# A change to a kernel

A Trainium2 kernel in Tile. Each change is traced through the code before it is run; then its result is given, and at the end why.

## The inputs

From the reference program:

~~~python
D_MODEL = 1024
BATCH = 1
SEQ = 256
DEPTH = 1
CHUNK = 64
Q_BLOCK = 128
ATT_WIDTH = D_MODEL // 2
ATT_HEAD_DIM = 64
ATT_HEADS = ATT_WIDTH // (2 * ATT_HEAD_DIM)
LRU_WIDTH = D_MODEL - ATT_WIDTH
LRU_BLOCKS = 8
LRU_BLOCK_DIM = LRU_WIDTH // LRU_BLOCKS
LRU_C = 8.0
CONV_WIDTH = 4
IN_COLS = 3 * ATT_WIDTH + 2 * LRU_WIDTH
N_EXPERTS = 32
TOP_K = 4
D_EXPERT = D_MODEL
SWIGLU_LIMIT = 7.0
SWIGLU_ALPHA = 1.702
EXPERT_BLOCK = 256
ALPHA = (2.0 * DEPTH) ** 0.25
BETA = (8.0 * DEPTH) ** -0.25
LN_EPS = 1e-5
SUBLN_EPS = 1e-5
kernel_name = "hybrid_diffattn_rglru_moe_deepnorm"
~~~

The reference program's inputs, by name, type and shape:

~~~text
x: float32 [1, 256, 1024]
ln0_g: float32 [1024]
ln0_b: float32 [1024]
w_in: float32 [1, 1024, 2560]
conv_w: float32 [1, 4, 512]
conv_b: float32 [1, 512]
w_rg_a: float32 [1, 8, 64, 64]
b_rg_a: float32 [1, 8, 64]
w_rg_x: float32 [1, 8, 64, 64]
b_rg_x: float32 [1, 8, 64]
lru_lambda: float32 [1, 512]
lam_q1: float32 [1, 64]
lam_k1: float32 [1, 64]
lam_q2: float32 [1, 64]
lam_k2: float32 [1, 64]
subln_g: float32 [1, 128]
w_out: float32 [1, 1024, 1024]
ln1_g: float32 [1, 1024]
ln1_b: float32 [1, 1024]
w_router: float32 [1, 1024, 32]
b_router: float32 [1, 32]
w_gu: float32 [1, 32, 1024, 2048]
b_gu: float32 [1, 32, 2048]
w_down: float32 [1, 32, 1024, 1024]
b_down: float32 [1, 32, 1024]
ln2_g: float32 [1, 1024]
ln2_b: float32 [1, 1024]
~~~

## The kernel

This version passes the check below. Parts that the changes do not touch are left out, as marked.

~~~python
import math
from contextlib import ExitStack
import concourse.bass as bass
import concourse.tile as tile
from concourse import mybir
from concourse._compat import with_exitstack
from concourse.masks import make_identity
F32 = mybir.dt.float32
F32R = mybir.dt.float32r
I32 = mybir.dt.int32
AF = mybir.ActivationFunctionType
OP = mybir.AluOpType
AX = mybir.AxisListType
ENG = mybir.EngineType
P = 128
D = 1024
T = 256
NT = T // P
KT = D // P
H = 4
NE = 32
CAP = 64
OCAP = 32
ALPHA = 2.0 ** 0.25
EPS = 1e-5
LAM_INIT = 0.8 - 0.6 * math.exp(-0.0)
BIG = 1e30
BIGGEST = 3.4028234663852886e38
NW1 = 6
NW2 = 3
NW3 = 1
LATE = 12
# ... lines 33 to 39 stand in the diff
TKW = dict(schedule_with_timeline_sim=True)
GROUPS = [[e, e + 1] for e in range(0, NE, 2)]
@with_exitstack
def trunk(ctx, tc, x, ln0_g, ln0_b, w_in, conv_w, conv_b, w_rg_a, b_rg_a, w_rg_x, b_rg_x,
          lru_lambda, lam_q1, lam_k1, lam_q2, lam_k2, subln_g, w_out, ln1_g, ln1_b,
          w_router, b_router, w_gu, b_gu, w_down, b_down, ln2_g, ln2_b, out, dbg=None, nexp=NE):
    nc = tc.nc
    ctx.enter_context(tc.manual_schedule(engines={ENG.PE, ENG.SP}))
    V, A, PE, G, SP = nc.vector, nc.scalar, nc.tensor, nc.gpsimd, nc.sync
    PSUM = bass.MemoryType.PSUM
    def show(name, ap):
        if dbg and name in dbg:
            nc.gpsimd.dma_start(dbg[name], ap)
    keep = ctx.enter_context(tc.tile_pool(name="keep", bufs=1))
    wpool = ctx.enter_context(tc.tile_pool(name="wpool", bufs=NW1))
    sb, sa, sr = ExitStack(), ExitStack(), ExitStack()
    pb = sb.enter_context(tc.tile_pool(name="pb", bufs=1, side="right"))
    pr = sr.enter_context(tc.tile_pool(name="pr", bufs=1, side="right"))
    pa = sa.enter_context(tc.tile_pool(name="pa", bufs=1))
    s1p, s2p = ExitStack(), ExitStack()
    psp = s1p.enter_context(tc.tile_pool(name="psp", bufs=4, space=PSUM, side="right"))
    pss = s2p.enter_context(tc.tile_pool(name="pss", bufs=2, space=PSUM))
    wpool2 = []
    def f32(ap):
        return ap.bitcast(F32)
    def ps1(name):
        return psp.tile([P, 512], F32, tag="ps", name=name)
    def ps2(name):
        return pss.tile([P, 2, 512], F32, tag="sc", name=name)
    acc = [keep.tile([P, D], F32, name=f"acc{t}") for t in range(NT)]
    def kunit(t, name, shape=(P, D)):
        return keep.tile(list(shape), F32, tag=f"K{t}", name=name)
    def unit(tag, name, shape=(P, 4, T), dtype=F32):
        return pa.tile(list(shape), dtype, tag=tag, name=name)
# ... lines 74 to 82 left out
    def load_out(c):
        w = wtile(f"wout{c}").rearrange("p (j n) -> p j n", j=4)
        SP.dma_start(w, w_out[0][c * 512:(c + 1) * 512, :].rearrange("(j p) n -> p j n", p=P))
        return w
    tmps = [pa.tile([P, 2, T], F32, tag="s", bufs=SB, name=f"xn{k2}") for k2 in range(SB)]
    wg = unit("W", "wg", (P, 2, 4, P))
    kT = unit("U1", "kT")
    qT = unit("U3", "qT")
    xl = unit("U2", "xl", (P, 4, T + 3))
    xc = unit("U4", "xc")
    xo = unit("xo", "xo", (P, KT, T), F32R)
    lnb = [unit("A", "g0b", (P, D)), unit("B", "b0b", (P, D))]
# ... lines 95 to 104 stand in the diff
    for t in range(NT):
        for n in range(2):
            SP.dma_start(xt[t][:, n * 512:(n + 1) * 512], xf[:, t, n * 512:(n + 1) * 512])
    for i, r in enumerate((ln0_g, ln0_b)):
        SP.dma_start(rows_d[8 * i:8 * i + 8, :], r.rearrange("(k c) -> k c", c=P))
    win, wout = {}, {}
    win[0] = load_in(0, 4)
    win[1] = load_in(1, 2)
    for i, l in enumerate((lam_q1, lam_k1, lam_q2, lam_k2)):
        SP.dma_start(lamr[:, i, :], l)
    win[3] = load_in(3, 2)
    SP.dma_start(rows_c[0:16, :], conv_w[0].rearrange("w (b c) -> (w b) c", c=P))
    SP.dma_start(rows_c[16:20, :], conv_b.rearrange("o (b c) -> (o b) c", c=P))
    SP.dma_start(rows_c[20:24, :], b_rg_a[0].rearrange("(b two) d -> b (two d)", two=2))
    SP.dma_start(rows_c[24:28, :], b_rg_x[0].rearrange("(b two) d -> b (two d)", two=2))
    SP.dma_start(rows_c[28:32, :], lru_lambda.rearrange("o (b c) -> (o b) c", c=P))
    G.memset(wg, 0.0)
    for i, w in enumerate((w_rg_a, w_rg_x)):
        s = w[0].rearrange("(b two) c d -> two c b d", two=2)
        for g in range(2):
# ... lines 125 to 132 stand in the diff
    wout[0] = load_out(0)
    wr = pb.tile([P, KT, NE], F32, name="wr")
# ... lines 135 to 172 stand in the diff
    zero_t = keep.tile([P, 1], F32, name="zero_t")
    V.memset(zero_t, 0.0)
    A.activation(warm, eps_t, AF.Sqrt)
    ones = keep.tile([P, P], F32, name="ones")
    G.memset(ones, 1.0)
    G.iota(distm[:, 0:128], pattern=[[-1, 128]], base=0, channel_multiplier=1,
           allow_small_or_imprecise_dtypes=True)
    G.iota(distm[:, 128:384], pattern=[[-1, 256]], base=128, channel_multiplier=1,
           allow_small_or_imprecise_dtypes=True)
    before = pb.tile([P, P], F32, name="before")
    G.memset(before, 1.0)
    G.affine_select(out=before, in_=before, pattern=[[1, P]], compare_op=OP.is_gt, fill=0.0,
                    base=0, channel_multiplier=-1)
# ... lines 186 to 196 stand in the diff
        V.reciprocal(rs, rs)
        return mv, rs
    def split(hi, src, lo, eng=None, act=True):
        if act:
            A.activation(hi, src, AF.Copy)
        else:
            V.tensor_copy(hi, src)
        return (eng or V).tensor_sub(lo, src, f32(hi))
    def bcast_row(ps, rows, j, start=True, stop=True):
        PE.matmul(ps, ident[:16, j:j + 1].to_broadcast([16, P]), rows, start=start, stop=stop, skip_group_check=True)
# ... lines 207 to 217 left out
        (G if jp in LOP[c] else V).tensor_sub(lo, win[c][:, 2 * jp:2 * jp + 2], f32(hi))
    def split_in(c):
        last = None
        for jp in range(4):
# ... lines 222 to 224 left out
            if jp not in LOP[c]:
                last = i
        return last
    def split_out(c):
        for j in range(4):
            if (c, j) == (1, 3):
                hi = pr.tile([P, 1024], F32R, tag="hi", bufs=4, name="hio1_3")
                lo = keep.tile([P, D], F32R, tag="K1", name="loo1_3")
            else:
                hi, lo = pieces(f"o{c}_{j}")
            split(hi, wout[c][:, j], lo, G if j in LOP[5 + c] else V)
# ... lines 236 to 244 stand in the diff
    V.memset(f32(hold[:, 0:1]), 0.0)
    xh = pr.tile([P, KT, T], F32R, tag="xh", name="xh")
    pst = [psp.tile([P, 2, T], F32, tag="ps", name=f"xT{k2}") for k2 in range(4)]
    st0 = [pa.tile([P, 2, 6], F32, tag="st", bufs=2, name=f"st0_{t}") for t in range(NT)]
    def stats(t, h):
        V.bn_stats(st0[t][:, h], xt[t][:, h * 512:(h + 1) * 512])
    def rows_n(t, mv, rs):
        V.tensor_scalar(xt[t], xt[t], mv[:, 0:1], rs, op0=OP.subtract, op1=OP.mult)
        for k in range(KT):
            PE.transpose(pst[k // 2][:, k % 2, t * P:(t + 1) * P], xt[t][:, k * P:(k + 1) * P], ident)
# ... lines 255 to 273 left out
    with tc.manual_schedule(engines={ENG.DVE, ENG.Activation}):
# ... lines 275 to 281 left out
        mv1, rs1 = ln_var(st0[1], "ln0_1", pa)
# ... lines 283 to 310 left out
    def proj(c, ps, ks, ms=(0, 1, 2, 3)):
# ... lines 312 to 317 left out
        return [psp.tile([P, 2, T], F32, tag="ps", name=f"pj{c}_{h}") for h in range(2)]
# ... lines 319 to 321 left out
    ps = pj(0)
    proj(0, ps, range(KT))
    for h in range(2):
        A.activation(qT[:, 2 * h:2 * h + 2], ps[h], AF.Copy, scale=0.125)
    lo1 = split_in(1)
    ps = pj(1)
    proj(1, ps, range(KT))
    for h in range(2):
        A.activation(kT[:, 2 * h:2 * h + 2], ps[h], AF.Copy)
    with tc.issue_after(lo1.ins):
        for t in range(NT):
            for n in range(2):
                ns = slice(n * 512, (n + 1) * 512)
                V.tensor_mul(acc[t][:, ns], xt[t][:, ns], lnb[0][:, ns])
                V.tensor_add(acc[t][:, ns], acc[t][:, ns], lnb[1][:, ns])
    for t in range(NT):
        show(f"xn{t}", acc[t])
    show("qT", qT)
    show("kT", kT)
    lams = pa.tile([1, 2], F32, name="lams")
    lam1 = pa.tile([1, 1], F32, name="lam1")
    lam = pa.tile([P, 1], F32, name="lam")
    with tc.issue_after(ln_xo.ins):
        V.tensor_mul(lam2, lamr[:, 0::2, :], lamr[:, 1::2, :])
    V.tensor_reduce(lams, lam2, axis=AX.X, op=OP.add)
    A.activation(lams, lams, AF.Exp)
    V.tensor_sub(lam1, lams[:, 0:1], lams[:, 1:2])
    V.tensor_scalar(lam1, lam1, LAM_INIT, None, op0=OP.add)
    ps = ps2("ps_lam")[:, 0]
    PE.matmul(ps[:, 0:1], ones[0:1, :], lam1, start=True, stop=True)
    V.tensor_copy(lam, ps[:, 0:1])
    V.scalar_tensor_tensor(distm, distm, -1.0, distm, op0=OP.mult, op1=OP.max)
# ... lines 354 to 357 left out
    def scores(h):
# ... lines 359 to 372 left out
        for qt in range(NT):
            for m in range(2):
                sm["exp"] = A.activation(s[:, m, cols[qt]], s[:, m, cols[qt]], AF.Exp, bias=mx[:, qt, m:m + 1],
                                         scale=1.0, accum_out=zs[:, qt, m:m + 1])
# ... lines 377 to 394 left out
    proj(3, xps, range(5, 8))
    for h in range(2):
        A.activation(xl[:, 2 * h:2 * h + 2, 3:], xps[h], AF.Copy)
    split_in(2)
    for b in range(4):
        V.tensor_scalar(xc[:, b], xl[:, b, 3:3 + T], pc[:, 3, b:b + 1], pc[:, 4, b:b + 1], op0=OP.mult, op1=OP.add)
        for w in range(3):
            V.scalar_tensor_tensor(xc[:, b], xl[:, b, w:w + T], pc[:, w, b:b + 1], xc[:, b],
                                   op0=OP.mult, op1=OP.add)
    show("xc", xc)
    csp = pa.tile([P, 4], F32, name="csp")
    e1 = pa.tile([P, 4], F32, name="e1")
    s1 = pa.tile([P, 4], F32, name="s1")
    z1 = pa.tile([P, 4], F32, name="z1")
    h1 = pa.tile([P, 4], F32, name="h1")
    ncsp = pa.tile([P, 4], F32, name="ncsp")
    V.scalar_tensor_tensor(e1, pc[:, 7], -1.0, pc[:, 7], op0=OP.mult, op1=OP.max)
    A.activation(e1, e1, AF.Exp, scale=-1.0)
    G.tensor_scalar(s1, e1, 2.0, None, op0=OP.add)
    V.reciprocal(s1, s1)
    G.tensor_mul(s1, s1, e1)
    G.tensor_mul(z1, s1, s1)
# ... lines 417 to 421 left out
    G.tensor_scalar(h1, h1, 2.0, None, op0=OP.mult)
    G.tensor_scalar(csp, pc[:, 7], -1.0, 0.0, op0=OP.mult, op1=OP.max)
    G.tensor_add(csp, csp, h1)
    G.tensor_scalar(ncsp, csp, 8.0, None, op0=OP.mult)
# ... lines 426 to 437 left out
        ps = ps1(f"aT{h}")
# ... lines 439 to 450 left out
    for which, dst, bi in ((0, r_t, 5), (1, i_t, 6)):
        for h in range(2):
            ps = psp.tile([P, 2, T], F32, tag="ps", name=f"gate{which}_{h}")
# ... lines 454 to 463 left out
    th = kunit(0, "th", (P, 4, T))
    a2 = kunit(1, "a2", (P, 4, T))
    V.tensor_mul(i_t, i_t, xc)
    with tc.issue_after(sig.ins):
        for b in range(4):
            A.activation(th[:, b], r_t[:, b], AF.Tanh, scale=ncsp[:, b:b + 1])
        for b in range(4):
# ... lines 471 to 476 stand in the diff
    gb1 = keep.tile([P, 2, KT], F32, name="gb1")
    ps = ps1("gb1_ps")
    small_transpose(gsub, row_s, ps, 1)
    V.tensor_scalar(gsub, gsub, 1.0 - LAM_INIT, None, op0=OP.mult)
    small_transpose(gb1.rearrange("p r k -> p (r k)"), rows_1, ps1("gb1_ps"), 16)
    on = unit("U2", "on", (P, NT, H, P))
    ms = pa.tile([P, NT, H], F32, name="ms")
# ... lines 484 to 510 left out
    atto = pa.tile([P, 4, T], F32R, tag="atto", name="atto")
# ... lines 512 to 521 left out
    rec = unit("U4", "rec")
# ... lines 523 to 527 left out
    gl = kunit(1, "gl", (P, 4, T))
    rech = unit("A", "rech", dtype=F32R)
    reco = unit("B", "reco", dtype=F32R)
    with tc.issue_after(msq.ins):
        for h in range(2):
            hs = slice(2 * h, 2 * h + 2)
            A.activation(gl[:, hs], gps[h], AF.Gelu_apprx_tanh)
            V.tensor_mul(rec[:, hs], rec[:, hs], gl[:, hs])
            split(rech[:, hs], rec[:, hs], reco[:, hs])
    show("rec", rec)
    split_out(1)
    ps = ps2("cw_ps")[:, 0]
    PE.matmul(ps[:, :2 * NE], ones, wsum, start=True, stop=False, skip_group_check=True)
    PE.matmul(ps[:, NE:2 * NE], ones[0:1, :], br, start=False, stop=True, skip_group_check=True)
    V.tensor_copy(cwb, ps[:, :2 * NE].rearrange("p (a b) -> p a b", a=2))
    mix = [[ps1(f"mix{t}_{n}") for n in range(2)] for t in range(NT)]
    def out_mm(t, n, h, o, hl, first, last):
        ts, ns = slice(t * P, (t + 1) * P), slice(n * 512, (n + 1) * 512)
        for i, (a, b) in enumerate(((h[:, ts], hl[0][:, ns]), (o[:, ts], hl[0][:, ns]), (h[:, ts], hl[1][:, ns]))):
            PE.matmul(mix[t][n], a, b, start=first and i == 0, stop=last and i == 2)
    for j in range(4):
        for t in range(NT):
            for n in range(2):
                out_mm(t, n, atth[:, j], atto[:, j], halves[5, j], j == 0, False)
    def out_rec(t, n, js=range(4)):
        for j in js:
# ... lines 554 to 570 stand in the diff
    n1 = [kunit(t, f"n1_{t}") for t in range(NT)]
    rT = pr.tile([P, KT, T], F32, tag="xh", name="rT")
    sel = keep.tile([P, NT, NE], F32, name="sel")
    gate = keep.tile([P, NT, NE], F32, name="gate")
    posm = keep.tile([P, NT, NE], F32, name="posm")
    st1 = [pb.tile([P, 2, 6], F32, tag="st", bufs=2, name=f"st1_{t}") for t in range(NT)]
    def residual(t, n):
        ns = slice(n * 512, (n + 1) * 512)
        V.scalar_tensor_tensor(acc[t][:, ns], acc[t][:, ns], ALPHA, mix[t][n], op0=OP.mult, op1=OP.add)
        V.bn_stats(st1[t][:, n], acc[t][:, ns])
    def rows_t(t, n):
        ps = ps2(f"rT{t}_{n}")[:, 0] if t == 0 else ps1(f"rT{t}_{n}")
        for j in range(4):
            k = n * 4 + j
            PE.transpose(ps[:, j * P:(j + 1) * P], acc[t][:, k * P:(k + 1) * P], ident)
        return A.activation(rT[:, n * 4:n * 4 + 4, t * P:(t + 1) * P], ps.rearrange("p (j n) -> p j n", j=4), AF.Copy)
    def logits(t, ps, ks=range(KT)):
        for k in ks:
# ... lines 589 to 601 stand in the diff
        V.max(m, l[:, :NE])
        V.tensor_scalar(r[:, 0:1], m[:, 0:1], -1.0, None, op0=OP.mult)
# ... lines 604 to 611 stand in the diff
    out_rec(0, 1)
    residual(0, 1)
    mv0, rs0 = ln_finish(st1[0], "ln1_0", pb)
    out_rec(1, 0)
    residual(1, 0)
    rows_t(0, 0)
    rows_t(0, 1)
    out_rec(1, 1, range(2))
    lg = [ps1("lg0")[:, :NE]]
# ... lines 621 to 623 left out
    mv1, rs1 = ln_finish(st1[1], "ln1_1", pb)
    rows_t(1, 0)
    s2p.close()
    open_pgu()
    begin_gu(0, CAP, (0,))
    evac = rows_t(1, 1)
    lg.append(ps1("lg1")[:, :NE])
    logits(1, lg[1])
# ... lines 632 to 665 stand in the diff
    for _ in range(NW1 - NPRE + NW2):
        load_chunk()
    s1p.close()
    sr.close()
    sb.close()
    loop = ExitStack()
    wpool2.append(ctx.enter_context(tc.tile_pool(name="wpool9", bufs=NW3, reuse_waits="tile")))
    for _ in range(NW3):
        load_chunk()
    wk = loop.enter_context(tc.tile_pool(name="wk", bufs=2, side="right", reuse_waits="tile"))
    pdn = loop.enter_context(tc.tile_pool(name="pdn", bufs=1, space=PSUM, reuse_waits="tile", side="right"))
# ... lines 677 to 693 stand in the diff
            for t in range(NT):
# ... lines 695 to 701 stand in the diff
            else:
                A.activation(o, s, AF.Identity, bias=b, scale=g)
# ... lines 704 to 710 stand in the diff
        order += [(k, b) for b in range(nb) for k in range(KT - 2, KT)]
        for i, (k, b) in enumerate(order):
            if i == 3 * nb and mid:
# ... lines 714 to 720 stand in the diff
    def swiglu(e, ps, b, g):
        ns = slice(b * 256, (b + 1) * 256)
        l = wk.tile([P, 256], F32, tag="l", name=f"l{e}")
        s = wk.tile([P, 256], F32, tag="sg", name=f"sg{e}")
        V.tensor_scalar(g[:, ns], ps[b][:, 0::2], 7.0, None, op0=OP.min)
        A.activation(s, g[:, ns], AF.Sigmoid, scale=1.702)
        V.tensor_scalar(l, ps[b][:, 1::2], 7.0, -7.0, op0=OP.min, op1=OP.max)
        V.scalar_tensor_tensor(l, l, 1.0, g[:, ns], op0=OP.add, op1=OP.mult)
        V.tensor_mul(g[:, ns], l, s)
    def act_t(e, g, b, at):
        ps = mc(f"actT_ps{e}")
        for c in range(2):
# ... lines 733 to 795 stand in the diff
            with tc.If(cv > CAP + OCAP, preferred_fallthrough_block=False):
                f(e, 1, aof)
                f(e, 2, aof)
                with tc.If(cv > CAP + 3 * OCAP, preferred_fallthrough_block=False):
                    for i in range(3, NOF):
                        f(e, i, aof)
    def value(ap):
        return nc.values_load(ap, engines=[ENG.PE, ENG.DVE, ENG.Activation], min_val=0, max_val=T)
    aof = wk.tile([P, NOF, 2, P], F32, bufs=1, name="aof")
    def overflow(e):
# ... lines 806 to 813 stand in the diff
        if i < len(GROUPS):
            es = GROUPS[i]
            if i not in xgs:
                xgs[i] = gather(es, CAP, posm[:, :, es[0]:es[-1] + 1], eng, "g", 2)
            gather_mm(*xgs[i], half)
    def start_acc(n):
        ns = slice(n * 512, (n + 1) * 512)
        bd = wk.tile([NE, 512], F32, tag="bd", bufs=1, name=f"bd{n}")
        A.dma_start(bd, b_down[0][:, ns])
        gT = wk.tile([NE, T], F32, tag="gT", bufs=1, name=f"gT{n}")
        rows = wk.tile([16, P], F32, tag="rows", bufs=1, name=f"rows{n}")
        G.tensor_scalar(rows, rows_1, ALPHA, None, op0=OP.mult)
        ps = mc(f"gT{n}")
        for t in range(NT):
            PE.transpose(ps[:NE, t * P:(t + 1) * P], gate[:, t], ident)
        V.tensor_copy(gT, ps[:NE, :T])
        pg = mc(f"g1_{n}")
        for k in range(4):
            bcast_row(pg[:, k * P:(k + 1) * P], rows, 4 * n + k, k == 0)
        for t in range(NT):
            tmp = gtile(f"x{n}_{t}")
            ab = mc(f"ab{n}_{t}")
            V.tensor_mul(tmp, n1[t][:, ns], pg)
            PE.matmul(ab, gT[:, t * P:(t + 1) * P], bd, start=True, stop=False, skip_group_check=True)
            for k in range(4):
                bcast_row(ab[:, k * P:(k + 1) * P], rows, KT + 4 * n + k, False)
# ... lines 840 to 887 stand in the diff
_OUTS = [((1, 256, 1024), 'float32')]
def kernel(**inputs):
    import numpy as _np
    import concourse.bacc as _bacc
    import concourse.tile as _tile
    from concourse import mybir as _mybir
# ... lines 894 to 896 left out
    for name in _INS:
        a = _np.ascontiguousarray(inputs[name])
        arrays[f"in_{name}_dram"] = a
        args.append(nc.dram_tensor(f"in_{name}_dram", a.shape, _mybir.dt.from_np(a.dtype), kind="ExternalInput").ap())
    for i, (shape, dtype) in enumerate(_OUTS):
        dt = _mybir.dt.from_np(_np.dtype(dtype))
        args.append(nc.dram_tensor(f"out_{i}_dram", shape, dt, kind="ExternalOutput").ap())
# ... lines 904 to 907 left out
~~~

## The check

Each version is built for the chip and then run in the instruction-level simulator with its race detector on. The run must end, and the outputs must be finite and agree with the reference within bounds. A version can fail by a data race, a semaphore race, a deadlock, NaN or inf, wrong values, a read of memory that it has not written, or a refusal by the build. The simulator fills memory that was never written with NaN and refuses most reads of bytes that still belong to an earlier tile. Tile gives a tile its slot at its first write; tiles of one tag take their slots in the order in which the code first writes them, while other ready work may be reordered; a deadlock over slots is found when the kernel is built. The race detector takes semaphore waits and drains, with what follows from them, as order. Queue order serves between TensorE's matmuls and transposes, except in the row-tile case below; on another engine it does not order a compute instruction's write after an earlier compute instruction's read, whatever the distance. It also counts as data races, when nothing orders them, two engines on one PSUM bank and 32-partition quadrant, reads included; two matmuls from different row tiles of one tiling mode into one bank and quadrant; and two Pool instructions in which different Q7 cores both read or both write the same 16 partitions, the cores being counted from each operand's start partition. A wait on an engine's compute instruction covers its earlier compute instructions. Most reads of SBUF or PSUM bytes last written under another tensor's name are refused, padding included.

## Change 1, to the kernel above

~~~diff
--- before.py
+++ after.py
@@ -33,7 +33,7 @@
 NPRE = 4
 SLOTS = (0, 0, 0, 0, 1, 0, 2, 0, 3, 4)
 NOF = (T - CAP) // OCAP
-WARM = (9, 0)
+WARM = (9, 0, 2, 2)
 SB = 4
 LOP = ((0, 2, 3), (1, 3), (1, 3), (0, 1, 3), (0, 1, 2, 3), (0, 2), (1,))
 RING = 1024
@@ -95,10 +95,9 @@
     distm = pa.tile([P, 384], F32, name="distm")
     lamt = pa.tile([1, 6, 64], F32, name="lamt")
     lamr, lam2 = lamt[:, 0:4], lamt[:, 4:6]
-    rows_d = pa.tile([16, P], F32, name="rows_d")
-    rows_c = pa.tile([32, P], F32, name="rows_c")
+    rows_d = pa.tile([16, P], F32, tag="rows", name="rows_d")
+    rows_c = pa.tile([32, P], F32, tag="rows", name="rows_c")
     rows_1 = keep.tile([16, P], F32, name="rows_1")
-    rows_2 = keep.tile([16, P], F32, name="rows_2")
     row_s = pa.tile([1, P], F32, name="row_s")
     xf = x.rearrange("b (t p) d -> p (b t) d", p=P)
     xt = [kunit(t, f"x{t}") for t in range(NT)]
@@ -125,8 +124,6 @@
             SP.dma_start(wg[g * 64:(g + 1) * 64, i, :, g * 64:(g + 1) * 64], s[g])
     for i, r in enumerate((ln1_g, ln1_b)):
         SP.dma_start(rows_1[8 * i:8 * i + 8, :], r[0].rearrange("(k c) -> k c", c=P))
-    for i, r in enumerate((ln2_g, ln2_b)):
-        SP.dma_start(rows_2[8 * i:8 * i + 8, :], r[0].rearrange("(k c) -> k c", c=P))
     SP.dma_start(row_s, subln_g)
     win[2] = load_in(2, 2)
     win[4] = load_in(4, 2)
@@ -135,38 +132,40 @@
     SP.dma_start(wr, w_router[0].rearrange("(j p) e -> p j e", p=P))
     br = pb.tile([1, NE], F32, name="br")
     SP.dma_start(br, b_router)
-    bgu = keep.tile([P, 512], F32, name="bgu")
+    bgu = pa.tile([P, 512], F32, tag="atto", name="bgu")
+    bgs = [keep.tile([P, 512], F32R, name=f"bgu{i}") for i in range(2)]
     for q in range(4):
         SP.dma_start(bgu[q * 32:(q + 1) * 32, :], b_gu[0][:, q * 512:(q + 1) * 512])
     wout[1] = load_out(1)
     nchunk = [0]
     W = {}
+    seq = [(e, c) for e in range(nexp - 2) for c in range(6)]
+    seq += [(nexp - 2 + i // 4, i % 4) for i in range(8)] + [(e, c) for e in (nexp - 2, nexp - 1) for c in (4, 5)]
     def load_chunk():
         i = nchunk[0]
         nchunk[0] += 1
-        e, c = divmod(i, 6)
-        if e >= nexp:
+        if i >= len(seq):
             return
+        e, c = seq[i]
         w = wtile(f"we{e}_{c}", SLOTS[i % len(SLOTS)])
         if c < 4:
             v = w.rearrange("p (j n) -> p j n", j=2)
-            s = w_gu[0, e][c * 256:(c + 1) * 256, :].rearrange("(j p) n -> p j n", p=P)
-            SP.dma_start(v, s)
+            SP.dma_start(v, w_gu[0, e][c * 256:(c + 1) * 256, :].rearrange("(j p) n -> p j n", p=P))
         else:
             v = w.rearrange("p (g j n) -> p g j n", g=2, j=2)
             s = w_down[0, e].rearrange("(g c j p) n -> p g c j n", g=2, c=2, p=P)[:, :, c - 4]
-            if e == nexp - 1 and c == 5:
-                for j in range(2):
-                    for g in range(2):
-                        SP.dma_start(v[:, g, j], s[:, g, j])
-            else:
+            for j in (slice(0, 1), slice(1, 2)) if i == len(seq) - 1 else (slice(0, 2),):
                 for g in range(2):
-                    SP.dma_start(v[:, g], s[:, g])
+                    SP.dma_start(v[:, g, j], s[:, g, j])
         W[e, c] = v
+    def w_dn(e, k, c0, n):
+        return W[e, 4 + k % 4 // 2][:, k // 4, k % 2, c0:c0 + n]
     for _ in range(NPRE):
         load_chunk()
     ident = keep.tile([P, P], F32, name="ident")
     make_identity(nc, ident)
+    identr = keep.tile([P, P], F32R, name="identr")
+    G.tensor_copy(identr, ident)
     warm = keep.tile([P, 1], F32, name="warm")
     eps_t = keep.tile([P, 1], F32, name="eps_t")
     V.memset(eps_t, EPS)
@@ -186,11 +185,12 @@
     iota2 = keep.tile([P, 2, CAP], F32, name="iota2")
     G.iota(iota2, pattern=[[0, 2], [1, CAP]], base=1, channel_multiplier=0,
            allow_small_or_imprecise_dtypes=True)
+    sq = {}
     def ln_var(st, name, pool):
         mv = pool.tile([P, 2], F32, tag="mv", bufs=2, name=f"mv_{name}")
         V.bn_aggr(mv, st)
         rs = pool.tile([P, 1], F32, tag="rs", bufs=2, name=f"rs_{name}")
-        A.activation(rs, mv[:, 1:2], AF.Sqrt, bias=eps_t, scale=1.0)
+        sq[name] = A.activation(rs, mv[:, 1:2], AF.Sqrt, bias=eps_t, scale=1.0)
         return mv, rs
     def ln_finish(st, name, pool):
         mv, rs = ln_var(st, name, pool)
@@ -236,9 +236,9 @@
             halves[5 + c, j] = hi, lo
     lps = [ps2(f"lnb{i}") for i in range(2)]
     wps = [lps[1][:, i] for i in range(2)]
-    def busy(n):
+    def busy(n, ps=None):
         for i in range(n):
-            PE.matmul(wps[0][:, :P], ident, ident, start=True, stop=True)
+            PE.matmul(wps[0][:, :P] if ps is None else ps, ident, ident, start=True, stop=True)
     busy(WARM[0])
     gb = pa.tile([P, 2, KT], F32, name="gb")
     hold = pr.tile([P, 1024], F32R, tag="hi", bufs=4, name="hold")
@@ -471,6 +471,7 @@
             aexp = A.activation(r_t[:, b], r_t[:, b], AF.Exp, scale=csp[:, b:b + 1])
     V.tensor_mul(a2, r_t, r_t)
     V.scalar_tensor_tensor(th, a2, 1.0, th, op0=OP.add, op1=OP.mult)
+    split(bgs[0], bgu, bgs[1], act=False)
     gps = pj(4)
     proj(4, gps, range(0, 2))
     gsub = pa.tile([P, 1], F32, name="gsub")
@@ -554,17 +555,18 @@
             out_mm(t, n, rech[:, j], reco[:, j], halves[6, j], False, j == 3)
     pgu, begun = [], {}
     def open_pgu():
-        pgu.append(ctx.enter_context(tc.tile_pool(name="pgu", bufs=4, space=PSUM, reuse_waits="tile")))
+        pgu.append(ctx.enter_context(tc.tile_pool(name="pgu", bufs=3, space=PSUM, reuse_waits="tile")))
     def begin_gu(e, w=CAP, bs=None):
         n = 2 * D * w // P
         ps = begun.pop(e, {}) if w == CAP else {}
         for b in range(n // 512) if bs is None else bs:
-            ps[b] = (pgu[0].tile([P, 512], F32, tag="gu", name=f"h{e}_{b}") if w == CAP else
-                     pdn.tile([P, 512], F32, tag="dn", name=f"h{e}"))
-            for g in range(P // w):
-                q = (g * n + b * 512) // 512
-                PE.matmul(ps[b][g * w:(g + 1) * w], ident[:, 32 * q + e:32 * q + e + 1].to_broadcast([P, w]), bgu,
-                          start=True, stop=False, skip_group_check=True)
+            if b in ps:
+                continue
+            ps[b] = pgu[0].tile([P, 512], F32, tag="gu", name=f"h{e}_{b}") if w == CAP else mc(f"h{e}")
+            ng = P // w
+            pick = identr.rearrange("p (g c) -> p g c", g=ng)[:, :, 32 * b + e:32 * b + e + 1].to_broadcast([P, ng, w])
+            for i in range(2):
+                PE.matmul(ps[b], pick, bgs[i], start=i == 0, stop=False, skip_group_check=True)
         if w == CAP:
             begun[e] = ps
         return ps
@@ -589,13 +591,16 @@
             PE.matmul(ps, rT[:, k, t * P:(t + 1) * P], wrg[:, k], start=k == 0, stop=k == KT - 1)
     def small(tag, t, n):
         return pb.tile([P, n], F32, tag=tag, bufs=2, name=f"{tag}{t}")
-    L, m8, rem = [], [], []
+    L, rem = [], []
     def top4(t, ps, mv, rs):
         nm, lb = small("nm", t, 1), small("lb", t, NE)
-        l, m, r, z = (small(n, t, w) for n, w in (("L", NE + 4), ("m8", 8), ("rem", 2), ("z", NE + 4)))
-        L.append(l), m8.append(m), rem.append(r)
+        m, z = small("m8", t, 8), small("z", t, NE + 4)
+        l, r = keep.tile([P, NE + 4], F32, name=f"L{t}"), keep.tile([P, 2], F32, name=f"rem{t}")
+        L.append(l), rem.append(r)
         V.memset(l[:, NE:], -BIGGEST)
         V.tensor_scalar(nm, mv[:, 0:1], rs, -1.0, op0=OP.mult, op1=OP.mult)
+        if t:
+            normal(t, mv, rs, nm)
         V.scalar_tensor_tensor(lb, cwb[:, 0], nm, cwb[:, 1], op0=OP.mult, op1=OP.add)
         V.scalar_tensor_tensor(l[:, :NE], ps, rs, lb, op0=OP.mult, op1=OP.add)
         show(f"logits{t}", l[:, :NE])
@@ -604,8 +609,11 @@
         V.memset(m[:, 4:8], -BIGGEST)
         V.match_replace(z, m, l, -BIGGEST)
         return V.tensor_tensor(sel[:, t], z[:, :NE], l[:, :NE], op=OP.not_equal)
-    def normal(t, mv, rs):
-        V.tensor_scalar(n1[t], acc[t], mv[:, 0:1], rs, op0=OP.subtract, op1=OP.mult)
+    def normal(t, mv, rs, nm=None):
+        if nm is None:
+            V.tensor_scalar(n1[t], acc[t], mv[:, 0:1], rs, op0=OP.subtract, op1=OP.mult)
+        else:
+            A.activation(n1[t], acc[t], AF.Identity, bias=nm, scale=rs)
         G.memset(acc[t], 0.0)
     out_rec(0, 0)
     residual(0, 0)
@@ -632,34 +640,23 @@
     begin_gu(0, CAP, (1,))
     top4(0, lg[0], mv0, rs0)
     normal(0, mv0, rs0)
-    normal(1, mv1, rs1)
     pos = [ps1(f"pos{t}")[:, :NE] for t in range(NT)]
+    cps = ps1("cnt_ps")
     PE.matmul(pos[0], before, sel[:, 0], start=True, stop=True)
     PE.matmul(pos[1], ones, sel[:, 0], start=True, stop=False)
-    last = top4(1, lg[1], mv1, rs1)
+    busy(WARM[2], cps[:, P:2 * P])
+    top4(1, lg[1], mv1, rs1)
     PE.matmul(pos[1], before, sel[:, 1], start=False, stop=True)
-    cps = ps1("cnt_ps")
     for t in range(NT):
         PE.matmul(cps[0:1, :NE], ones[:, 0:1], sel[:, t], start=t == 0, stop=t == NT - 1)
     for t in range(NT):
         placed = V.scalar_tensor_tensor(posm[:, t], pos[t], 1.0, sel[:, t], op0=OP.add, op1=OP.mult)
-    begin_gu(1)
+    begin_gu(1, CAP, (0,))
+    busy(WARM[3], cps[:, P:2 * P])
     cnt = keep.tile([1, NE], I32, name="cnt")
-    cpad = keep.tile([1, NE + 2], F32, name="cpad")
-    cmax = keep.tile([1, NE + 1], I32, name="cmax")
+    cpad = keep.tile([1, NE + 1], F32, name="cpad")
+    cmax = keep.tile([1, NE], I32, name="cmax")
     V.memset(cpad, 0.0)
-    V.tensor_copy(cnt, cps[0:1, :NE])
-    V.tensor_copy(cpad[:, 1:NE + 1], cps[0:1, :NE])
-    V.tensor_tensor(cmax, cpad[:, 0:NE + 1], cpad[:, 1:NE + 2], op=OP.max)
-    with tc.issue_after(evac.ins), tc.issue_after(placed.ins):
-        for t in range(NT):
-            A.activation(L[t], L[t], AF.Exp, bias=rem[t][:, 0:1], scale=1.0)
-            V.tensor_mul(L[t][:, :NE], L[t][:, :NE], sel[:, t])
-            V.tensor_reduce(rem[t][:, 1:2], L[t][:, :NE], axis=AX.X, op=OP.add)
-            V.reciprocal(rem[t][:, 1:2], rem[t][:, 1:2])
-            V.tensor_scalar(gate[:, t], L[t][:, :NE], rem[t][:, 1:2], None, op0=OP.mult)
-    show("gate", gate)
-    show("posm", posm)
     sa.close()
     for i in range(NW2):
         wpool2.append(ctx.enter_context(tc.tile_pool(name=f"wpool{i + 2}", bufs=1, reuse_waits="tile")))
@@ -677,17 +674,19 @@
     pmc = loop.enter_context(tc.tile_pool(name="pmc", bufs=3, space=PSUM, reuse_waits="tile", side="right"))
     def mc(name):
         return pmc.tile([P, 512], F32, tag="mc", name=name)
+    hot = []
     def gather(es, width, pm, eng, tag, bufs):
         n = len(es) * width
         S = wk.tile([P, NT, n], F32, tag=f"S{tag}", bufs=bufs, name=f"S{es[0]}")
         for t in range(NT):
             for i in range(len(es)):
-                eng.tensor_scalar(S[:, t, i * width:(i + 1) * width], iota2[:, 0, 0:width], pm[:, t, i:i + 1],
-                                  None, op0=OP.is_equal)
-        xg = wk.tile([P, KT, n], F32, tag=f"xg{tag}", bufs=bufs, name=f"xg{es[0]}")
-        return S, xg
-    def gather_mm(S, xg, half):
+                last = eng.tensor_scalar(S[:, t, i * width:(i + 1) * width], iota2[:, 0, 0:width], pm[:, t, i:i + 1],
+                                         None, op0=OP.is_equal)
+        hot.append(last)
+        return S, [], tag
+    def gather_mm(S, xg, tag, half):
         n = S.shape[-1]
+        xg.append(wk.tile([P, 4, n], F32, tag=f"xg{tag}", bufs=2 if tag == "o" else 3, name=f"xg{half}"))
         ps = mc("xg_ps")
         ks = range(half * 4, half * 4 + 4)
         for k in ks:
@@ -695,7 +694,7 @@
                 PE.matmul(ps[:, (k % 4) * n:(k % 4 + 1) * n], n1[t][:, k * P:(k + 1) * P], S[:, t],
                           start=t == 0, stop=t == NT - 1)
         for k in ks:
-            o, s = xg[:, k], ps[:, (k % 4) * n:(k % 4 + 1) * n]
+            o, s = xg[half][:, k % 4], ps[:, (k % 4) * n:(k % 4 + 1) * n]
             g, b = gb1[:, 0, k:k + 1], gb1[:, 1, k:k + 1]
             if half:
                 V.tensor_scalar(o, s, g, b, op0=OP.mult, op1=OP.add)
@@ -704,7 +703,7 @@
     def gu_mm(e, xg, o, w, mid=None):
         ng = P // w
         n = 2 * D // ng
-        ps = begun.pop(e) if e in begun and w == CAP else begin_gu(e, w)
+        ps = begin_gu(e, w)
         begun.pop(e, None)
         nb = n // 512
         order = [(k, b) for k in range(KT - 2) for b in range(nb)]
@@ -714,7 +713,7 @@
                 mid()
             for g in range(ng):
                 c0 = g * n + b * 512
-                PE.matmul(ps[b][g * w:(g + 1) * w], xg[:, k, o:o + w],
+                PE.matmul(ps[b][g * w:(g + 1) * w], xg[k // 4][:, k % 4, o:o + w],
                           W[e, k // 2][:, k % 2, c0:c0 + 512],
                           start=False, stop=k == KT - 1, skip_group_check=True)
         return ps
@@ -733,63 +732,74 @@
             PE.transpose(ps[:, c * P:(c + 1) * P], g[:, (2 * b + c) * P:(2 * b + c + 1) * P], ident)
         A.activation(at, ps[:, :2 * P].rearrange("p (c n) -> p c n", c=2), AF.Copy)
     def gtile(e):
-        return wk.tile([P, 512], F32, tag="g", name=f"g{e}")
-    def down_mm(e, at, w, tag, bufs):
-        ng = P // w
-        n = D // ng
-        nb = KT // ng
-        ps = pdn.tile([P, 512], F32, tag="dn", name=f"y{e}")
-        for c in range(nb):
-            for q in range(ng):
-                k = q * nb + c
-                for g in range(ng):
-                    PE.matmul(ps[g * w:(g + 1) * w, :n], at[:, c, q * w:(q + 1) * w],
-                              W[e, 4 + k % 4 // 2][:, k // 4, k % 2, g * n:(g + 1) * n],
-                              start=c == 0 and q == 0, stop=c == nb - 1 and q == ng - 1, skip_group_check=True)
-        y = wk.tile([P, n], F32, tag="y" + tag, bufs=bufs, name=f"ysb{e}")
-        A.activation(y, ps[:, :n], AF.Copy)
-        return y
-    def gate_t(e, w, pm, eng, tag, bufs):
-        sg = wk.tile([P, NT, P], F32, tag="sgate" + tag, bufs=bufs, name=f"sgate{e}")
-        for t in range(NT):
-            if w == CAP:
-                eng.tensor_scalar(sg[:, t], iota2.rearrange("p a b -> p (a b)"), pm[:, t, 0:1],
-                                  gate[:, t, e:e + 1], op0=OP.is_equal, op1=OP.mult)
-            else:
-                for g in range(P // w):
-                    eng.tensor_scalar(sg[:, t, g * w:(g + 1) * w], iota2[:, 0, 0:w], pm[:, t, 0:1],
-                                      gate[:, t, e:e + 1], op0=OP.is_equal, op1=OP.mult)
-        ps = mc(f"gt_ps{e}")
-        for t in range(NT):
-            PE.transpose(ps[:, t * P:(t + 1) * P], sg[:, t], ident)
-        gt = wk.tile([P, T], F32, tag="gtT" + tag, bufs=bufs, name=f"gtT{e}")
-        A.activation(gt, ps[:, :T], AF.Copy)
+        return wk.tile([P, 512], F32, tag="g", bufs=1, name=f"g{e}")
+    def down_mm(e, at, ps):
+        for k in (0, 4, 1, 5, 2, 6, 3, 7):
+            for n in range(2):
+                gs = slice((n + e) % 2 * CAP, (n + e) % 2 * CAP + CAP)
+                PE.matmul(ps[n][gs], at[:, k % 4, k // 4 * CAP:(k // 4 + 1) * CAP], w_dn(e, k, n * 512, 512),
+                          start=k == 0, stop=k == KT - 1, skip_group_check=True)
+    def dtiles(e):
+        return [pdn.tile([P, 512], F32, tag=f"dn{n}", name=f"y{e}_{n}") for n in range(2)]
+    def ytile(e, n):
+        return wk.tile([P, 512], F32, tag=f"y{n}", bufs=1, name=f"ysb{e}_{n}")
+    def gate_rows(e):
+        sg = wk.tile([P, NT, 3 * CAP], F32, tag="sgate", bufs=1, name=f"sgate{e}")
+        for i in range(3):
+            for t in range(NT):
+                o = e + i % 2
+                G.tensor_scalar(sg[:, t, i * CAP:(i + 1) * CAP], iota2[:, 0], posm[:, t, o:o + 1],
+                                gate[:, t, o:o + 1], op0=OP.is_equal, op1=OP.mult)
+        return sg
+    def gate_t(e, sg):
+        ps = mc(f"gt_ps{e}").rearrange("p (n t) -> p n t", n=2)
+        for n in range(2):
+            for t in range(NT):
+                PE.transpose(ps[:, n, t * P:(t + 1) * P], sg[:, t, n * CAP:n * CAP + P], ident)
+        gt = wk.tile([P, 2, T], F32, tag="gtT", bufs=1, name=f"gtT{e}")
+        A.activation(gt, ps, AF.Copy)
         return gt
-    def combine(e, w, y, gt):
-        n = y.shape[-1]
-        for t in range(NT):
-            for g0 in range(0, P // w, 2):
-                pp = [mc(f"cb{e}_{t}_{g0 + g}") for g in range(2)]
-                for g in range(2):
-                    gs = slice((g0 + g) * w, (g0 + g + 1) * w)
-                    PE.matmul(pp[g][:, :n], gt[gs, t * P:(t + 1) * P], y[gs, :], start=True, stop=True)
-                for g in range(2):
-                    ns = slice((g0 + g) * n, (g0 + g + 1) * n)
-                    V.tensor_add(acc[t][:, ns], acc[t][:, ns], pp[g][:, :n])
+    def combine(t, n, y, gt, pp):
+        PE.matmul(pp, gt[:, n, t * P:(t + 1) * P], y, start=True, stop=True)
+        ns = slice(n * 512, (n + 1) * 512)
+        V.tensor_add(acc[t][:, ns], acc[t][:, ns], pp)
     def shifted(e, i):
         pm = wk.tile([P, NT, 1], F32, tag="pm", name=f"pm{e}_{i}")
         V.tensor_scalar(pm, posm[:, :, e:e + 1], -float(CAP + i * OCAP), None, op0=OP.add)
         return pm
     def more_up(e, i, aof):
-        S, xg = gather([e], OCAP, shifted(e, i), V, "o", 1)
+        xg = gather([e], OCAP, shifted(e, i), V, "o", 1)
         for half in range(2):
-            gather_mm(S, xg, half)
-        g = gtile(e)
-        swiglu(e, gu_mm(e, xg, 0, OCAP), 0, g)
+            gather_mm(*xg, half)
+        g = wk.tile([P, 512], F32, tag="bd", bufs=1, name=f"go{e}")
+        swiglu(e, gu_mm(e, xg[1], 0, OCAP), 0, g)
         act_t(e, g, 0, aof[:, i])
     def more_down(e, i, aof):
-        gt = gate_t(e, OCAP, shifted(e, i), V, "o", 1)
-        combine(e, OCAP, down_mm(e, aof[:, i], OCAP, "o", 1), gt)
+        pm = shifted(e, i)
+        ng, n = P // OCAP, 256
+        sg = wk.tile([P, NT, P], F32, tag="sgateo", bufs=1, name=f"sgateo{e}")
+        for t in range(NT):
+            for g in range(ng):
+                V.tensor_scalar(sg[:, t, g * OCAP:(g + 1) * OCAP], iota2[:, 0, 0:OCAP], pm[:, t, 0:1],
+                                gate[:, t, e:e + 1], op0=OP.is_equal, op1=OP.mult)
+        ps = mc(f"gto_ps{e}")
+        for t in range(NT):
+            PE.transpose(ps[:, t * P:(t + 1) * P], sg[:, t], ident)
+        gt = wk.tile([P, T], F32, tag="gtTo", bufs=1, name=f"gtTo{e}")
+        A.activation(gt, ps[:, :T], AF.Copy)
+        ps = mc(f"yo{e}")
+        for k in range(KT):
+            for g in range(ng):
+                PE.matmul(ps[g * OCAP:(g + 1) * OCAP, :n], aof[:, i, k % 2, k // 2 * OCAP:(k // 2 + 1) * OCAP],
+                          w_dn(e, k, g * n, n), start=k == 0, stop=k == KT - 1, skip_group_check=True)
+        y = wk.tile([P, n], F32, tag="yo", bufs=1, name=f"yo{e}")
+        A.activation(y, ps[:, :n], AF.Copy)
+        for t in range(NT):
+            for g in range(ng):
+                gs, ns = slice(g * OCAP, (g + 1) * OCAP), slice(g * n, (g + 1) * n)
+                pp = mc(f"cbo{e}_{t}_{g}")
+                PE.matmul(pp[:, :n], gt[gs, t * P:(t + 1) * P], y[gs, :], start=True, stop=True)
+                V.tensor_add(acc[t][:, ns], acc[t][:, ns], pp[:, :n])
     def levels(cv, f, e, aof):
         with tc.If(cv > CAP, preferred_fallthrough_block=False):
             f(e, 0, aof)
@@ -806,8 +816,9 @@
         with tc.If(value(cmax[0:1, e:e + 1]) > CAP, preferred_fallthrough_block=False):
             if e > 0:
                 levels(value(cnt[0:1, e - 1:e]), more_down, e - 1, aof)
-            if e < nexp:
-                levels(value(cnt[0:1, e:e + 1]), more_up, e, aof)
+            levels(value(cnt[0:1, e:e + 1]), more_up, e, aof)
+            if e == nexp - 1:
+                levels(value(cnt[0:1, e:e + 1]), more_down, e, aof)
     where = {e: (i, j) for i, g in enumerate(GROUPS) for j, e in enumerate(g)}
     xgs = {}
     def need(i, eng, half):
@@ -840,48 +851,116 @@
             V.tensor_add(tmp, tmp, ab)
             V.tensor_add(acc[t][:, ns], acc[t][:, ns], tmp)
     need(0, V, 0)
+    S0 = hot[0]
+    V.tensor_copy(cnt, cps[0:1, :NE])
+    V.tensor_copy(cpad[:, 1:NE + 1], cps[0:1, :NE])
+    V.tensor_tensor(cmax, cpad[:, 0:NE], cpad[:, 1:NE + 1], op=OP.max)
+    with tc.issue_after(evac.ins), tc.issue_after(sq["ln1_1"].ins), tc.issue_after(S0.ins):
+        for t in range(NT):
+            A.activation(L[t], L[t], AF.Exp, bias=rem[t][:, 0:1], scale=1.0)
+            V.tensor_mul(L[t][:, :NE], L[t][:, :NE], sel[:, t])
+            V.tensor_reduce(rem[t][:, 1:2], L[t][:, :NE], axis=AX.X, op=OP.add)
+            V.reciprocal(rem[t][:, 1:2], rem[t][:, 1:2])
+            V.tensor_scalar(gate[:, t], L[t][:, :NE], rem[t][:, 1:2], None, op0=OP.mult)
+    show("gate", gate)
+    show("posm", posm)
     show("cnt", cnt)
-    pend = None
-    for e in range(nexp):
+    def first(e):
         gi, gj = where[e]
-        overflow(e)
         ps = gu_mm(e, xgs[gi][1], gj * CAP, CAP, None if e else lambda: need(0, V, 1))
         while nchunk[0] < min(6 * nexp, 6 * e + 4 + NW1 + NW2 + NW3):
             load_chunk()
         g = gtile(e)
         for b in range(2):
             swiglu(e, ps, b, g)
-        if e > 0:
-            combine(*pend)
-        if 0 <= e - min(LATE, nexp - 2) < 2:
-            start_acc(e - min(LATE, nexp - 2))
-        gt = gate_t(e, CAP, posm[:, :, e:e + 1], G, "", 1)
-        need(gi + 1, G, gj)
-        at = wk.tile([P, 4, P], F32, tag="actT", name=f"actT{e}")
+        return g
+    def turned(e, g, tag="actT", bufs=1):
+        at = wk.tile([P, 4, P], F32, tag=tag, bufs=bufs, name=f"actT{e}")
         for b in range(2):
             act_t(e, g, b, at[:, 2 * b:2 * b + 2])
-        pend = (e, CAP, down_mm(e, at, CAP, "", 1), gt)
-    if pend is not None:
-        combine(*pend)
-    overflow(nexp)
+        return at
+    def finish(t):
+        if pend:
+            for n in range(2):
+                combine(t, n, pend[0][n], pend[1], mc(f"cb{e}_{n}"))
+    pend = None
+    for e in range(nexp - 1):
+        overflow(e)
+        g = first(e)
+        finish(e % 2)
+        if e % 2 == 0:
+            sg = gate_rows(e)
+        else:
+            gt = gate_t(e, sg)
+        need(where[e][0] + 1, G, where[e][1])
+        at = turned(e, g)
+        if 0 <= e - min(LATE, nexp - 3) < 2:
+            start_acc(e - min(LATE, nexp - 3))
+        if e % 2 == 0:
+            ps = dtiles(e)
+        if e < nexp - 2:
+            down_mm(e, at, ps)
+        if e % 2:
+            pend = [ytile(e, n) for n in range(2)], gt
+            for n in range(2):
+                A.activation(pend[0][n], ps[n], AF.Copy)
+    e = nexp - 1
+    g = first(e)
+    overflow(e)
+    fps = [[mc(f"fin{t}_{n}") if (t, n) == (1, 1) else
+            pgu[0].tile([P, 512], F32, tag="gu", name=f"fin{t}_{n}") for n in range(2)] for t in range(NT)]
+    for t in range(NT):
+        for n in range(2):
+            PE.matmul(fps[t][n], ident, acc[t][:, n * 512:(n + 1) * 512], start=True, stop=False)
+            if t == 1:
+                PE.matmul(fps[t][n], pend[1][:, n, P:], pend[0][n], start=False, stop=False)
+    gt = gate_t(e, sg)
+    at2 = turned(e, g, "xgg", 3)
+    down_mm(e - 1, at, ps)
+    lnc = [kunit(i, n) for i, n in enumerate(("g2b", "b2b"))]
+    for i, row in enumerate((ln2_g, ln2_b)):
+        SP.dma_start(lnc[i], row.to_broadcast([P, D]))
+    down_mm(e, at2, ps)
+    of = out.rearrange("b (t p) d -> p (b t) d", p=P)
+    y = [ytile(e, n) for n in range(2)]
+    st2 = [wk.tile([P, 2, 6], F32, tag="st2", name=f"st2_{t}") for t in range(NT)]
+    def scaled_rows(t, n):
+        ns = slice(n * 512, (n + 1) * 512)
+        mv, rs = ln2[t]
+        V.scalar_tensor_tensor(acc[t][:, ns], fps[t][n], mv[:, 0:1], lnc[0][:, ns], op0=OP.subtract, op1=OP.mult)
+        V.scalar_tensor_tensor(acc[t][:, ns], acc[t][:, ns], rs, lnc[1][:, ns], op0=OP.mult, op1=OP.add)
+    with tc.manual_schedule(engines={ENG.DVE, ENG.Activation}):
+        A.activation(warm, eps_t, AF.Sqrt)
+        A.activation(y[0], ps[0], AF.Copy)
+        V.tensor_copy(y[1], ps[1])
+        for t in range(NT):
+            for n in range(2):
+                PE.matmul(fps[t][n], gt[:, n, t * P:(t + 1) * P], y[n], start=False, stop=True)
+        ln2 = []
+        for t in range(NT):
+            for n in range(2):
+                V.bn_stats(st2[t][:, n], fps[t][n])
+                if (t, n) == (1, 0):
+                    V.reciprocal(ln2[0][1], ln2[0][1])
+            ln2.append(ln_var(st2[t], f"ln2_{t}", wk))
+        ns = slice(512, 1024)
+        mv, rs = ln2[1]
+        nm = wk.tile([P, 1], F32, bufs=1, name="nm")
+        a = acc[1][:, ns]
+        V.scalar_tensor_tensor(acc[0][:, :512], fps[0][0], ln2[0][0][:, 0:1], lnc[0][:, :512],
+                               op0=OP.subtract, op1=OP.mult)
+        V.reciprocal(rs, rs)
+        V.tensor_scalar(nm, mv[:, 0:1], rs, -1.0, op0=OP.mult, op1=OP.mult)
+        A.activation(a, fps[1][1], AF.Identity, bias=nm, scale=rs)
+        G.tensor_mul(a, a, lnc[0][:, ns])
+        G.tensor_add(a, a, lnc[1][:, ns])
+        V.scalar_tensor_tensor(acc[0][:, :512], acc[0][:, :512], ln2[0][1], lnc[1][:, :512], op0=OP.mult, op1=OP.add)
+        scaled_rows(0, 1)
+        scaled_rows(1, 0)
+    for t, n in ((0, 0), (0, 1), (1, 0), (1, 1)):
+        ns = slice(n * 512, (n + 1) * 512)
+        SP.dma_start(of[:, t, ns], acc[t][:, ns])
     loop.close()
-    fin = ctx.enter_context(tc.tile_pool(name="fin", bufs=1, side="right", reuse_waits="tile"))
-    g2b = fin.tile([P, D], F32, name="g2b")
-    b2b = fin.tile([P, D], F32, name="b2b")
-    SP.dma_start(g2b, ln2_g.to_broadcast([P, D]))
-    SP.dma_start(b2b, ln2_b.to_broadcast([P, D]))
-    of = out.rearrange("b (t p) d -> p (b t) d", p=P)
-    for t in range(NT):
-        st = fin.tile([P, 2, 6], F32, tag="st2", bufs=2, name=f"st2_{t}")
-        for h in range(2):
-            V.bn_stats(st[:, h], acc[t][:, h * 512:(h + 1) * 512])
-        mv, rs = ln_finish(st, f"ln2_{t}", fin)
-        for n in range(2):
-            ns = slice(n * 512, (n + 1) * 512)
-            V.tensor_scalar(acc[t][:, ns], acc[t][:, ns], mv[:, 0:1], rs, op0=OP.subtract, op1=OP.mult)
-            V.tensor_mul(acc[t][:, ns], acc[t][:, ns], g2b[:, ns])
-            G.tensor_add(acc[t][:, ns], acc[t][:, ns], b2b[:, ns])
-            SP.dma_start(of[:, t, ns], acc[t][:, ns])
 _INS = ['x', 'ln0_g', 'ln0_b', 'w_in', 'conv_w', 'conv_b', 'w_rg_a', 'b_rg_a', 'w_rg_x', 'b_rg_x',
         'lru_lambda', 'lam_q1', 'lam_k1', 'lam_q2', 'lam_k2', 'subln_g', 'w_out', 'ln1_g', 'ln1_b',
         'w_router', 'b_router', 'w_gu', 'b_gu', 'w_down', 'b_down', 'ln2_g', 'ln2_b']
~~~

### Trace

1. Hunks, in order.
   - `WARM` gains two counts.
   - `rows_d` and `rows_c` share `pa` tag `rows`; `rows_2` goes.
   - `bgu` moves to `pa` tag `atto`; F32R `bgs[0..1]` and `identr` enter `keep`.
   - `load_chunk` follows `seq`; `w_dn` is added.
   - `ln_var` records its Sqrt; `busy` takes a PSUM target; `split(bgs[0], bgu, bgs[1])` is added.
   - `pgu` drops from 4 banks to 3; `begin_gu` uses two full-width matmuls.
   - `L` and `rem` move to `keep`; `normal(1)` goes to ScalarE; the count and gate blocks move below `need(0, V, 0)`.
   - `xg` becomes two half tiles, bufs 3. The down projection pairs experts in `dn0`/`dn1`; gates are paired.
   - The tail accumulates in `fps` and normalises from PSUM; `lnc` takes K0/K1.

2. Tag `rows`: SP runs in written order, so the first `rows_c` DMA waits for `rows_d`'s release. Can PE then be waiting on something SP loads later? `rows_d` feeds the first norm's gains, and `xt`, `win[0]` and `win[1]` are queued ahead of `rows_c`. The transposes themselves stand in omitted lines. A cycle would need PE to wait, before its last read of `rows_d`, on `rows_c` or on something SP loads after it; no printed line shows that.

3. Tag `atto`: `bgu` (2 KiB) is written by SP and last read by the added `split`, which is coded before `atto = pa.tile(...)`, so the slot passes in order. `split` writes both `bgs` tiles before the first `begin_gu`; `G.tensor_copy(identr, ident)` writes `identr`. Both matmul operands are F32R.

4. Bias columns. For CAP, `ng=2`, so the pick reads column `64g+32b+e`. The old index was `32q+e` with `q=2g+b`, the same number. For OCAP it is `32g+e` with `b=0`, also equal. The start matmul covers all 128 partitions, hence all four quadrants, and the later half-height matmuls carry `start=False`. The Trainium skill states that a first matmul clears the bank over the quadrants it writes, so no half keeps stale bits.

5. Banks: `pgu` 3, `pdn` 2 (`dn0`, `dn1`), `pmc` 3, which makes 8. Before `s1p.close()` it is `psp` 4 plus `pgu` 3. Begun tiles are h0_0, h0_1, h1_0. `overflow(0)` traces `more_up`, whose `begun.pop(e, None)` drops the begun entry; `begin_gu` then rebuilds the missing banks with their bias. Is a half-begun bank lost? Only the begun tiles are lost, and each is released after its own matmuls.

6. Chunks. `seq` has 180+8+4 = 192 entries. After `first(e)` loads run to index 6e+13, displacing up to 6e+3, which is `(e,3)`, already read. At e=30 indices 188..191 displace 178..181: `(29,4)`, `(29,5)`, `(30,0)`, `(30,1)`. `down_mm(29)`, `overflow(30)` and `gu_mm(30)` stand earlier on PE. At e=31, `W[31,0..3]` are 184..187, never displaced, so `more_up(31)` after `first(31)` still finds them.

7. `xg` halves: group 0 takes two tiles, group 1 half 0 the third. Half 1, in trip e=1, follows `gu_mm(1)`, the last reader of group 0. In trip 0 `mid` runs at k=3 and half 1 is first read at k=4. `at2` borrows `xgg` with the same shape after group 15's reads.

8. Pairing. `down_mm`, e even: n=0 on rows 0..63, n=1 on 64..127; e odd: the reverse. `sg` holds e, e+1, e in 64-column strips; n=0 reads 0..127 and n=1 reads 64..191, giving e+1 then e. They agree. The two experts occupy different quadrants of a bank, so the second `start` leaves the first sum alone.

9. Single buffers. Pair (0,1): y and `gt` are written at e=1, t=0 is combined at e=2, t=1 at e=3 before `gate_t(3)` and the new y. At the end, pair (28,29) combines t=0 at e=30; its t=1 goes through `pend[1][:, n, P:]` into `fps[1]`. `at(30)` can stay live beside `at2` because `at2` has another tag. `gate_rows(30)` supplies `gate_t(31)`. In `start_acc`, `tmp` reuses the one `g` slot after `turned` has read it.

10. Moved reads past pool closes. `L`, `rem`, `sel`, `gate`, `posm` are all in `keep`. That matters, since the softmax block is issued after `S0`, and `S0` sits in `wk`, on the right side where `pb` was. But `cps = ps1("cnt_ps")` is in `psp`, and `V.tensor_copy(cnt, cps[0:1, :NE])` now follows `s1p.close()` and the opening of `pmc`. Could `xg_ps` overwrite it? Tile's release of a tile depends on all of its accessors, so a reused bank waits for these copies. Is that a cycle? The copies depend on PE's count matmuls, already issued, and on `cnt`/`cpad` in `keep`; they do not need `xg_ps`. PE would merely wait. What the builder does with an access traced after the close is not shown, and stays a risk.

11. `busy(WARM[3], cps[:, P:2*P])` follows the count group. It clears bits, not data, and writes columns 128..255 only. The Vector read comes after, with Tile ordering the bank. At the first `busy` there, `cps` needs a fourth slot: `lg0` is released by `top4(0)`, which precedes it.

12. Counts: `cpad` holds 0 then 32 counts; `cmax[e]` is the larger of counts e-1 and e. `overflow(31)` runs up and down for expert 31 before `fps` reads `acc`.

13. Tail. `fps` takes three `gu` slots and one `mc`; the `gu` ones free up after `swiglu(31)`, leaving two `mc` slots for `gate_t` and `act_t`. `lnc` replaces `n1`, whose last readers are coded earlier. `(x-mean)·g·rs+b` and `(x·rs+nm)·g+b` are both the norm; `rs` of t=0 is inverted at (1,0), of t=1 before `nm`. ScalarE and VectorE read separate `dn` banks and, after `bn_stats`, separate `fps` banks. Each Vector instruction takes only one PSUM tensor.

14. Space: `keep` gains about 2 to 3 KiB. `wk` loses more than it gains (`xgg` 8 to 6 KiB, `actT` and `g` halved, against `y`, `gtT` and `sgate`). The total cannot be formed.

15. No printed line leads to a certain failure. The riskiest access is the late read of `cps`; the release that depends on every accessor closes it. Behind it come the shared `rows` slot, whose PE order is unseen, and space. The forecast is a pass.

Verdict before the run: it passes the check (chance of passing: 68 in 100).

### Result

The version was refused by the build.

~~~text
AssertionError: matmul: the stationary operand (lhsT) lowers to [[128, 128], [64, 2], [0, 64]], which must be a [K, M] pattern with exactly one free dimension (got 3 dims including the partition dim); slice or rearrange lhsT so its free dims merge (the compiler back end: "RHS AP can only have one free dimension")
  line 984, in kernel: trunk(tc, *args)
  line 636, in trunk: begin_gu(0, CAP, (0,))
  line 569, in begin_gu: PE.matmul(ps[b], pick, bgs[i], start=i == 0, stop=False, skip_group_check=True)
~~~

## Trying a fix

The build refuses the stationary operand of the bias matmul, traced from `begin_gu(0, CAP, (0,))`. With `w=CAP=64`, `ng=2`, `identr.rearrange("p (g c) -> p g c", g=ng)` followed by the one-column slice and `to_broadcast([P, ng, w])` gives partition pair `[128, 128]`, then `[64, 2]` for the two groups and `[0, 64]` for the repeats. A jump of 64 followed by a zero step cannot merge, so two free dims remain where one is allowed. OCAP would fail too, with `[32, 4]` and `[0, 32]`. The change's `pick` line set it off; the old code broadcast one column per group. One repair is to have the same 128 columns laid out contiguously. Copying them into an F32R tile keeps the full-width F32R matmuls; half-height F32R outputs occur nowhere in the printed lines. The other printed stationary slices have one free dim.

~~~diff
--- before.py
+++ after.py
@@ -165,6 +165,5 @@
     ident = keep.tile([P, P], F32, name="ident")
     make_identity(nc, ident)
-    identr = keep.tile([P, P], F32R, name="identr")
-    G.tensor_copy(identr, ident)
+    picks = [keep.tile([P, P], F32R, name=f"pick{i}") for i in range(2)]
     warm = keep.tile([P, 1], F32, name="warm")
     eps_t = keep.tile([P, 1], F32, name="eps_t")
@@ -565,7 +564,8 @@
             ps[b] = pgu[0].tile([P, 512], F32, tag="gu", name=f"h{e}_{b}") if w == CAP else mc(f"h{e}")
             ng = P // w
-            pick = identr.rearrange("p (g c) -> p g c", g=ng)[:, :, 32 * b + e:32 * b + e + 1].to_broadcast([P, ng, w])
+            pick = ident.rearrange("p (g c) -> p g c", g=ng)[:, :, 32 * b + e:32 * b + e + 1].to_broadcast([P, ng, w])
+            V.tensor_copy(picks[b].rearrange("p (g c) -> p g c", g=ng), pick)
             for i in range(2):
-                PE.matmul(ps[b], pick, bgs[i], start=i == 0, stop=False, skip_group_check=True)
+                PE.matmul(ps[b], picks[b], bgs[i], start=i == 0, stop=False, skip_group_check=True)
         if w == CAP:
             begun[e] = ps
~~~

Each `picks[b]` lowers to one contiguous free dim of 128, and VectorE takes the two-level broadcast as a source. The copy writes F32R, as `split` already does. Tile orders it after the earlier bias matmuls that read the tile; in overflow blocks VectorE is among the engines loaded. `keep` grows by 512 bytes per partition over `identr`. The remaining risks were hidden by this refusal: the total space and the read of `cps` after its pool closes. Chance of passing: 62 in 100.

The patched version passed the check.

The run confirms that the build takes the dense 128-column operand and that the late `cps` read and the space total pass with it. The patched version was not run on a chip. The patch cures the fault and keeps the full-width F32R matmuls. It gives up the direct read of `identr`: each bank's bias matmuls now wait for a VectorE copy, which waits for the earlier matmuls on that `picks` tile.

## Why change 1 failed

The deciding rule comes from the message: a stationary operand must be a [K, M] pattern with exactly one free dimension. Two free dimensions with counts above 1 merge only if the outer step equals the inner step times the inner count, and a zero inner step makes that product 0. Before the change, a separate matmul for each group `g` kept the broadcast at one free dimension of step 0.

On a chip. The build refuses this version, so no program exists and nothing reaches a chip.

The trace in hindsight. Step 3 closed the new stationary operand with "Both matmul operands are F32R", and step 4, as to that operand, checked only which column the pick reads. Dtype and column numbers were right; the shape of the access pattern was assumed legal. Step 4 had the 64-element stride between groups in hand and the diff prints the repeat within a group, but the trace never wrote the operand out as step and count pairs. Set against the removed `.to_broadcast([P, w])`, that would have shown an extra dimension that no other printed matmul has on its stationary side.

Step 15's "No printed line leads to a certain failure" is false for that reason, since every build reaches this call. The risks it ranked, the late `cps` read, the shared `rows` slot and space, play no part in the refusal. The patched version keeps the `cps` and `rows` lines, adds 512 bytes per partition to `keep`, and passes, so under this check none of the three is a fault. The column, bank, chunk and half-tile counts hold on a recount.

To carry over. When a change gives a plain matmul (no DoubleRow `perf_mode`) a strided or broadcast stationary operand, write its free dimensions as step and count pairs and check that they merge into one, since this build refuses more.
